# A change to a kernel

A Trainium2 kernel in Tile. Each change is traced through the code before it is run; then its result is given, and at the end why.

## The inputs

From the reference program:

~~~python
D_MODEL = 1024
BATCH = 1
SEQ = 2048
DEPTH = 2
HEAD_DIM = 64
Q_HEADS = 8
KV_HEADS = 2
GROUP = Q_HEADS // KV_HEADS
ATTN_WIDTH = Q_HEADS * HEAD_DIM
KV_WIDTH = KV_HEADS * HEAD_DIM
WINDOW = 128
BLOCK = 128
POOL_WIDTH = D_MODEL - ATTN_WIDTH
POOL_WINDOWS = (2, 4, 8, 16)
POOL_GROUPS = len(POOL_WINDOWS)
POOL_GC = POOL_WIDTH // POOL_GROUPS
EVEN_IN = ATTN_WIDTH + 2 * KV_WIDTH + ATTN_WIDTH + POOL_WIDTH + POOL_WIDTH
EVEN_MIX = ATTN_WIDTH + POOL_WIDTH
CONV_WIDTH = D_MODEL
CONV_K = 31
ODD_IN = 3 * CONV_WIDTH
EPS = 1e-6
NEG = -1e30
N_EVEN = (DEPTH + 1) // 2
N_ODD = DEPTH // 2
kernel_name = "hybrid_swa_pool_conformer_sandwich"
_drawn_inputs = setup_inputs
def setup_inputs(seed: int = 0) -> dict:
    key = jax.random.key(seed)
    ks = jax.random.split(key, 16)
    f32 = jnp.float32
    nrm = lambda k, shape, s: jax.random.normal(k, shape, f32) * s
    return {
        'x': nrm(ks[0], (BATCH, SEQ, D_MODEL), 1.0),
        'pre_norm': 1.0 + nrm(ks[1], (DEPTH, D_MODEL), 0.05),
        'post_norm': 1.0 + nrm(ks[2], (DEPTH, D_MODEL), 0.05),
        'a_w_in': nrm(ks[3], (N_EVEN, D_MODEL, EVEN_IN), D_MODEL ** -0.5),
        'a_sinks': nrm(ks[4], (N_EVEN, Q_HEADS), 0.5),
        'b_pool_w': nrm(ks[5], (N_EVEN, POOL_GROUPS, POOL_GC, POOL_GC), POOL_GC ** -0.5),
        'b_pool_scale': 1.0 + nrm(ks[6], (N_EVEN, POOL_WIDTH), 0.1),
        'ab_w_out': nrm(ks[7], (N_EVEN, EVEN_MIX, D_MODEL), EVEN_MIX ** -0.5),
        'c_w_in': nrm(ks[8], (N_ODD, D_MODEL, ODD_IN), D_MODEL ** -0.5),
        'c_dw_w': nrm(ks[9], (N_ODD, CONV_K, 1, CONV_WIDTH), CONV_K ** -0.5),
        'c_dw_b': nrm(ks[10], (N_ODD, CONV_WIDTH), 0.02),
        'c_ln_g': 1.0 + nrm(ks[11], (N_ODD, CONV_WIDTH), 0.05),
        'c_ln_b': nrm(ks[12], (N_ODD, CONV_WIDTH), 0.02),
        'c_w_out': nrm(ks[13], (N_ODD, CONV_WIDTH, D_MODEL), CONV_WIDTH ** -0.5),
    }
def setup_inputs(seed=0):
    import zlib
    import numpy as np
    out = dict(_drawn_inputs(seed))
    spreads = {}
    factors = {'a_sinks': 4.598, 'c_ln_b': 4.863}
    for name, (base, spread) in spreads.items():
        noise = np.random.default_rng([zlib.crc32(name.encode()), seed]).standard_normal(out[name].shape)
        drawn = base * np.exp(spread * noise) if base else spread * noise
        out[name] = __import__('jax').numpy.asarray(drawn.astype(out[name].dtype))
    for name, factor in factors.items():
        out[name] = (out[name] * factor).astype(out[name].dtype)
    return out
~~~

## The kernel

This version passes the check below. Parts that the changes do not touch are left out, as marked.

~~~python
import concourse.bass as bass
import concourse.tile as tile
from concourse import mybir
from concourse.masks import make_identity
F32 = mybir.dt.float32
F32R = mybir.dt.float32r
AF = mybir.ActivationFunctionType
ALU = mybir.AluOpType
PSUM = bass.MemoryType.PSUM
DRAM = bass.MemoryType.DRAM
P = 128
D = 1024
KT = D // P
S = 2048
TH = 1024
NH = S // TH
BL = 512
HB = 256
NB = TH // BL
PH = 8
SG = TH // PH
PB = PH // NB
EPS = 1e-6
CK = 31
HIST = CK - 1
NJ = (CK + PH - 1 + PH - 1) // PH
GPT = P // 16
WIN = (2, 4, 8, 16)
SLOT = 1056
DVE_CONV = (0, 1, 3, 5)
PE_CONV = tuple(i for i in range(KT) if i not in DVE_CONV)
POOL_ORDER = (("u", 3), ("g", 3), ("u", 2), ("g", 2), ("u", 1), ("g", 1), ("u", 0), ("g", 0))
CONV_ORDER = (0, 1, 2, 3, 4, 5, 6, 7)
SLOTS = {
# ... lines 35 to 37 left out
LAG = 1.5
MARGIN = 0.15
class Flow:
    def __init__(self):
        self.t = {"P": 0.0, "V": 0.0, "A": 0.0, "G": 0.0, "S": 0.0}
        self.dma = 0.0
        self.wrote = {}
        self.read = {}
        self.tasks = []
        self.seq = 0
    @staticmethod
    def keys(ap):
        row = list(ap.ap)[0][0]
        lo = ap.offset % row if row else ap.offset
        hi = lo + sum(abs(st) * (n - 1) for st, n in list(ap.ap)[1:])
        return [(ap.name, c) for c in range(lo // 256, hi // 256 + 1)]
# ... lines 54 to 84 left out
    def spawn(self, gen, prio):
        self.seq += 1
        task = [prio, self.seq, gen, 0.0]
        self.tasks.append(task)
        self.tasks.sort(key=lambda q: q[:2])
        return task
    def step(self, task):
        try:
            task[3] = next(task[2])
        except StopIteration:
            self.tasks.remove(task)
# ... lines 96 to 108 left out
    def pump(self):
        while self.once():
            pass
    def wait(self, cond):
        while not cond():
            if self.once():
                continue
            later = [q[3] for q in self.tasks if q[3] is not None and q[3] + MARGIN > self.t["P"]]
            later += [x - LAG for x in (self.t["V"], self.t["A"]) if x - LAG > self.t["P"] + 1e-6]
            if not later:
                raise RuntimeError("nothing can run")
            self.t["P"] = max(self.t["P"], min(later) + MARGIN) + 0.01
class Engine:
    def __init__(self, flow, key, obj):
        self.flow, self.key, self.obj = flow, key, obj
# ... lines 124 to 170 left out
def trunk_kernel(tc, a):
    nc = tc.nc
    flow = Flow()
    V, A, G, T, Q = (Engine(flow, k, e) for k, e in zip("VAGPS", (nc.vector, nc.scalar, nc.gpsimd, nc.tensor, nc.sync)))
    pools = []
    def pool(name, **kw):
        p = tc.tile_pool(name=name, bufs=1, **kw)
        pools.append(p)
        return p.__enter__()
    cp = pool("cp")
    sb = pool("sb")
    ps = pool("ps", space=PSUM)
# ... lines 183 to 187 left out
    shapes = {
        "t2": [P, BL], "wr": [P, KT, P], "wh": [P, KT, P], "wl": [P, KT, P], "xh": [P, BL], "xr": [P, BL], "ab": [P, 2, 2 * P],
        "st": [P, 6, 8], "ms": [P, 4], "rs": [P, 4], "rh": [P, 8],
    }
    def make(tag, cols, dt):
        avail[tag] -= 1
        count[0] += 1
        where = ps if tag in ("mm", "a0", "a1", "pt", "pv") else sb
        shape = [P, SLOT] if tag == "s4" else shapes.get(tag, [P, BL])
        t = where.tile(shape, dt, tag=tag, name=f"{tag}_{count[0]}", bufs=SLOTS[tag])
        owner[t.name] = tag
        if freed[tag]:
            at = freed[tag].pop(0)
            if tag != "s4":
                for c in range(8):
                    flow.read[(t.name, c)] = (at, "-")
        return t[:, :cols] if tag == "s4" else t
    def get(tag, cols=TH, dt=F32):
        while avail[tag] <= 0:
            yield None
        if tag in ("a0", "a1", "pt", "pv") and freed[tag]:
            at = freed[tag][0]
            while avail[tag] <= 0 or at + MARGIN > flow.t["P"]:
                yield at if avail[tag] > 0 else None
                if freed[tag]:
                    at = freed[tag][0]
        return make(tag, cols, dt)
    def grab(tag, cols=TH, dt=F32):
        flow.wait(lambda: avail[tag] > 0)
        return make(tag, cols, dt)
    def put(*tiles):
        for t in tiles:
            tag = owner.pop(t.name)
            at = 0.0
            for c in range(8):
                k = (t.name, c)
                at = max(at, flow.read.get(k, (0, 0))[0], flow.wrote.get(k, (0, 0))[0])
            freed[tag].append(at)
            freed[tag].sort()
            avail[tag] += 1
    def until(cond):
        while not cond():
            yield None
    def spread_tasks(gens, width, prio):
        live = [0]
        def run(g):
            yield from g
            live[0] -= 1
        for g in gens:
            yield from until(lambda: live[0] < width)
            live[0] += 1
            flow.spawn(run(g), prio)
        yield from until(lambda: live[0] == 0)
    def const(shape, name, src=None):
        t = cp.tile(shape, F32, tag=name, name=name)
        if src is not None:
            Q.dma_start(out=t, in_=src)
        return t
    def permuted(t):
        return t.rearrange("f (p s) -> f s p", p=PH)
    def natural(t):
        return t.rearrange("f (s p) -> f s p", p=PH)
    def cols(b):
        return slice(b * BL, (b + 1) * BL)
    x1 = [[dr.tile([KT, P, BL], F32, tag=f"x1_{h}_{b}", name=f"x1_{h}_{b}") for b in range(NB)] for h in range(NH)]
    wseq = []
# ... lines 254 to 262 left out
    def w_load(go):
        for n, (name, i) in enumerate(wseq):
            yield from until(lambda: len(go) >= min(n, NB))
            raw = yield from get("wr")
            wraw.append((name, i, raw, Q.dma_start(out=raw, in_=a[name][i])))
    def w_split():
        for n in range(len(wseq), 0, -1):
# ... lines 270 to 275 left out
            else:
                yield from until(lambda: n > KT or len(last) == KT * NB)
                wh = (yield from get("s4", TH, F32R)).rearrange("p (k f) -> p k f", k=KT)
                wl = (yield from get("s4", TH, F32R)).rearrange("p (k f) -> p k f", k=KT)
            yield A.activation(wh, raw, AF.Copy)
            V.tensor_tensor(out=wl, in0=raw, in1=wh.bitcast(F32), op=ALU.subtract)
            put(raw)
            wready.append((name, i, wh, wl))
    def take(name, i):
        flow.wait(lambda: wready)
        got = wready.pop(0)
        assert got[:2] == (name, i), (got[:2], name, i)
        return got[2:]
    def project(w, src, b, ready=None, part=slice(0, BL), order=tuple(range(KT))):
        wh, wl = w
        bank = grab("mm")
        out = bank[:, :part.stop - part.start]
        for k in order:
            if ready is not None:
                flow.wait(lambda: ready(k, b))
            hi, lo = (t[:, part] for t in src(k, b))
            T.matmul(out, wh[:, k, :], hi, start=k == order[0], stop=False)
            T.matmul(out, wh[:, k, :], lo, start=False, stop=False)
            T.matmul(out, wl[:, k, :], hi, start=False, stop=k == order[-1])
            flow.pump()
        return bank, flow.t["P"]
    def colstats(accs, eps, n=4):
        st = yield from get("pt")
        for c in range(n):
            for acc in accs:
                at = T.matmul(st[:, c:c + 1], acc[:, c * P:(c + 1) * P], ones[:, :1], start=acc is accs[0], stop=acc is accs[-1])
        put(*accs)
        yield at
        return (yield from root(st[:, :n], eps, st))
    def root(total, eps, st):
        n = total.shape[-1]
        ms = yield from get("ms")
        at = V.tensor_scalar(ms[:, :n], total, 1.0 / D, eps, op0=ALU.mult, op1=ALU.add)
        put(st)
        yield at
        rs = yield from get("rs")
        at = G.tensor_tensor(out=rs[:, :n], in0=ms[:, :n], in1=mhalf[:, :n], op=ALU.pow)
        put(ms)
        yield at
        rh = yield from get("rh", dt=F32R)
        at = V.tensor_copy(rh[:, :n], rs[:, :n])
        yield at
        at = V.tensor_tensor(out=rh[:, 4:4 + n], in0=rs[:, :n], in1=rh[:, :n].bitcast(F32), op=ALU.subtract)
        put(rs)
        yield at
        return rh
    def across(rh, n=4):
        bc = yield from get("pv")
        for c in range(n):
            for e in range(2):
                at = T.matmul(bc[:, c * P:(c + 1) * P], rh[:, 4 * e + c:4 * e + c + 1].broadcast_to([P, P]), identr, start=e == 0, stop=e == 1)
        put(rh)
        yield at
        return bc
    def spread(rh, tag="t2"):
        bc = yield from across(rh)
        t = yield from get(tag)
        at = A.activation(t, bc, AF.Copy)
        put(bc)
        yield at
        return t
    def sum_squares(box, src, lat=None):
        if box[0] is None:
            box[0] = yield from get("t2")
            yield A.activation(box[0], src, AF.Square)
        else:
            q = yield from get("t2")
            yield A.activation(q, src, AF.Square)
            V.tensor_tensor(out=box[0], in0=box[0], in1=q, op=ALU.add)
            put(q)
    def split(src, hi, lo, hv, lv, sv):
        yield A.activation(hv, sv, AF.Copy)
        V.tensor_tensor(out=lv, in0=sv, in1=hv.bitcast(F32), op=ALU.subtract)
    def x_stats(half, b):
        parts = yield from get("st")
        for c in range(4):
            for e in range(2):
# ... lines 358 to 363 left out
        at = V.tensor_tensor(out=tot, in0=parts[:, 0, :4], in1=parts[:, 1, :4], op=ALU.add)
# ... lines 365 to 367 left out
    def halves(t):
        return t[:, :BL], t[:, BL:]
    def pairs(tiles):
        return lambda k, b: halves(tiles[b][k])
    def wide(tiles):
        return lambda k, b: tuple(t[:, cols(b)] for t in tiles[k])
    def h_tile(layer, x, f, b, rb, hs, have, own):
        at = V.scalar_tensor_tensor(x, x, pre[:, layer, f:f + 1], rb, op0=ALU.mult, op1=ALU.mult)
        yield at
        t = yield from get("s4", TH, F32R)
        hs[b][f] = t
        hi, lo = halves(t)
        yield A.activation(hi, x, AF.Copy)
        V.tensor_tensor(out=lo, in0=x, in1=hi.bitcast(F32), op=ALU.subtract)
        have[b].add(f)
        if own:
            put(x)
    def h_load(layer, half, b, f, rb, hs, have):
        x = yield from get("xh")
        yield Q.dma_start(out=x, in_=a["xn"][half, b, f] if layer == 0 else x1[half][b][f])
        yield from h_tile(layer, x, f, b, rb, hs, have, True)
    rss = {}
    def early_stats(half):
        yield 60.0
        for b in range(NB):
            rss[half, b] = yield from x_stats(half, b)
    def prep(layer, half, hs, have, prio):
        for b in range(NB):
            key = (layer, half, b) if layer else (half, b)
            yield from until(lambda: key in rss)
            rb = yield from spread(rss[key])
            yield from spread_tasks([h_load(layer, half, b, f, rb, hs, have) for f in range(KT)], 2, prio)
            put(rb)
    def prep_first(b, hs, have, go):
        yield from until(lambda: len(go) == b)
        xt = []
        for j in range(KT // 2):
            t = yield from get("s4")
            at = Q.dma_start(out=t.rearrange("p (f t) -> p f t", f=2), in_=a["xn"][0, b, 2 * j:2 * j + 2].rearrange("f p t -> p f t"))
            xt += [(t[:, :BL], at), (t[:, BL:], at)]
        go.append(b)
        box = [None]
        def tile(f, x, at):
            yield at
            t = yield from get("s4", TH, F32R)
            hs[b][f] = t
            hi, lo = halves(t)
            yield A.activation(hi, x, AF.Copy, scale=pre[:, 0, f:f + 1])
            V.scalar_tensor_tensor(lo, x, pre[:, 0, f:f + 1], hi.bitcast(F32), op0=ALU.mult, op1=ALU.subtract)
            have[b].add(f)
        def squares(f, x, at):
            yield at
            yield from until(lambda: f in have[b])
            yield from sum_squares(box, x)
            if f % 2:
                put(xt[f - 1][0])
        flow.spawn(spread_tasks([tile(f, *x) for f, x in enumerate(xt)], 3, 1 + b), 1 + b)
        yield from spread_tasks([squares(f, *x) for f, x in enumerate(xt)], 1, 3 + b)
        yield flow.t["V"]
        rs = yield from colstats([box[0]], EPS)
        rb0[b] = yield from spread(rs, "xr")
    def scaled(bank, b):
        if b is None:
            return bank
        yield from until(lambda: b in rb0)
        t = yield from get("t2")
        yield V.tensor_tensor(out=t, in0=bank, in1=rb0[b], op=ALU.mult)
        put(bank)
        return t
    ident = const([P, P], "ident")
    make_identity(nc, ident)
    identr = cp.tile([P, P], F32R, tag="identr", name="identr")
    V.tensor_copy(identr, ident)
    ones = const([P, P], "ones")
    G.memset(ones, 1.0)
    mhalf = const([P, 4], "mhalf")
    G.memset(mhalf, -0.5)
    pre = const([P, 2, KT], "pre", a["pre"])
    hs, have = [{} for _ in range(NB)], [set() for _ in range(NB)]
    go = []
    rb0 = {}
    flow.spawn(w_load(go), 0)
    flow.spawn(w_split(), 0)
    for b in range(NB):
        flow.spawn(prep_first(b, hs, have, go), 1 + b)
    flow.wait(lambda: len(go) == NB)
    post = const([P, 2, KT], "post", a["post"])
    sinks = const([P, 8], "sinks", a["sinks"])
    nsink = const([P, 8], "nsink")
    icnt = const([P, 4, 16], "icnt", a["icnt"])
    pscale = const([P, 4], "pscale", a["pscale"])
    khc = [cp.tile([P, P], F32R, tag=f"khc{e}", name=f"khc{e}") for e in range(2)]
    klc = cp.tile([P, P], F32R, tag="klc", name="klc")
    vc = const([P, P], "vc")
    uc = const([P, 4, 16], "uc")
    dwn = const([P, len(DVE_CONV), CK], "dwn", a["dwn"])
    dwb = const([P, KT], "dwb", a["dwb"])
    dwbp = const([P, KT * GPT], "dwbp", a["dwbp"])
    lng = const([P, KT], "lng", a["lng"])
    lnb = const([P, KT], "lnb", a["lnb"])
    mask = const([P, 16], "mask", a["mask"])
    lng2 = const([P, KT], "lng2")
    lnb2 = const([P, KT], "lnb2")
    gc = const([P, len(DVE_CONV), HIST], "gc")
    gpc = const([P, len(PE_CONV), GPT, 4], "gpc")
    def constants():
        yield 30.0
        for t in (uc, gc, gpc):
            G.memset(t, 0.0)
        V.tensor_scalar(nsink, sinks, -1.0, None, op0=ALU.mult)
        V.tensor_scalar(dwb, dwb, 2.0, None, op0=ALU.mult)
        V.tensor_scalar(dwbp, dwbp, 2.0, None, op0=ALU.mult)
        V.tensor_scalar(lng2, lng, 0.5, None, op0=ALU.mult)
        V.tensor_scalar(lnb2, lnb, 0.5, None, op0=ALU.mult)
    flow.spawn(constants(), 1)
    def evac(bank, at, dst, box, sc=None):
        yield at
        if sc is None:
            A.activation(dst, bank, AF.Copy)
        else:
            yield from until(lambda: sc in rb0)
            V.tensor_tensor(out=dst, in0=bank, in1=rb0[sc], op=ALU.mult)
        put(bank)
        box[0] += 1
    def gate(z, at, out, box, sc=None):
        yield at
        z = yield from scaled(z, sc)
        th = yield from get("t2")
        yield A.activation(th, z, AF.Tanh, scale=0.5)
        V.scalar_tensor_tensor(out, th, 1.0, z, op0=ALU.add, op1=ALU.mult)
        put(th, z)
        box[0] += 1
    def put_mix(prod, mix, k, b, perm, done):
        if len(mix[k]) == 0:
            hi = yield from get("s4", TH, F32R)
            lo = yield from get("s4", TH, F32R)
            mix[k] += [hi, lo]
        hi, lo = mix[k]
        if perm:
            sl = slice(b * BL // PH, (b + 1) * BL // PH)
            hv, lv, pv = permuted(hi)[:, sl, :], permuted(lo)[:, sl, :], natural(prod)
        else:
            hv, lv, pv = hi[:, cols(b)], lo[:, cols(b)], prod
        yield A.activation(hv, pv, AF.Copy)
        V.tensor_tensor(out=lv, in0=pv, in1=hv.bitcast(F32), op=ALU.subtract)
        done.add((k, b))
    def rows(e):
        return slice(e * 64, (e + 1) * 64)
    def keys_done(bank, at, kh, kl, b, box, sc):
        yield at
        bank = yield from scaled(bank, sc)
        for e in range(2):
            A.activation(kh[e][rows(e), cols(b)], bank[rows(e), :], AF.Copy)
        for e in range(2):
            V.tensor_copy(kh[e][rows(1 - e), cols(b)], bank[rows(e), :])
        for e in range(2):
            V.tensor_tensor(out=kl[rows(e), cols(b)], in0=bank[rows(e), :], in1=kh[e][rows(e), cols(b)].bitcast(F32), op=ALU.subtract)
        put(bank)
        box[0] += 1
    def queries_done(bank, at, q, b, box, sc):
        yield at
        bank = yield from scaled(bank, sc)
        for e in range(2):
            at = A.activation(q[e][rows(e), cols(b)], bank[rows(e), :], AF.Copy)
        yield at
        for e in range(2):
            V.tensor_tensor(out=q[e][rows(1 - e), cols(b)], in0=bank[rows(e), :], in1=q[e][rows(e), cols(b)].bitcast(F32), op=ALU.subtract)
        put(bank)
        box[0] += 1
    def values_done(bank, at, v, b, box, sc):
        yield at
        vt = yield from scaled(bank, sc)
        if sc is None:
            vt = yield from get("t2")
            at = A.activation(vt, bank, AF.Copy)
            put(bank)
            yield at
        bk = yield from get("pt")
        for c in range(4):
            at = T.transpose(bk[:, c * P:(c + 1) * P], vt[:, c * P:(c + 1) * P], ident)
        put(vt)
        yield at
        A.activation(v[:, cols(b)], bk, AF.Copy)
        put(bk)
        box[0] += 1
    def w24(t):
        return t.rearrange("p (e b) -> p e b", e=2)
    def scores(half, i, q, sg, keys, v, mix, done, ready, ended):
        kh, kl = keys
        ab = yield from get("ab")
        yield Q.dma_start(out=ab, in_=a["abias"][:, 2 * i:2 * i + 2, :])
        left = [NB]
        for g4 in range(NB):
            yield from until(lambda: ready[0] > g4 and ready[1] >= NB)
            st = yield from get("st")
            rmax, nmx, sums, esk, den, rden = (st[:, j, :] for j in range(6))
            sc = []
            for _ in range(2):
                sc.append((yield from get("s4")))
            for b in range(4):
                blk = g4 * 4 + b
                alone = half == 0 and blk == 0
                c0 = P if alone else 0
                qs = slice(blk * P, (blk + 1) * P)
                bks = []
                for e in range(2):
                    bks.append((yield from get(f"a{e}")))
                for e in range(2):
                    def score(out, ks, hi, lo):
                        T.matmul(out, q[e][:, qs], hi[:, ks], start=True, stop=False)
                        return T.matmul(out, q[e][rows(e), qs], lo[rows(e), ks], start=False, stop=True)
                    bk = bks[e]
                    if blk > 0:
                        at = score(bk[:, :2 * P], slice((blk - 1) * P, (blk + 1) * P), kh[e], kl)
                    else:
                        if not alone:
                            score(bk[:, :P], slice(0, P), khc[e], klc)
                        at = score(bk[:, P:2 * P], slice(0, P), kh[e], kl)
                yield at
                for e in range(2):
                    so = sc[e][:, b * 2 * P + c0:(b + 1) * 2 * P]
                    at = V.tensor_tensor_reduce(
                        out=so, in0=bks[e][:, c0:2 * P], in1=ab[:, e, c0:], scale=0.125, scalar=-3.0e38,
                        op0=ALU.add, op1=ALU.max, accum_out=rmax[:, e * 4 + b:e * 4 + b + 1])
                    put(bks[e])
                yield at
            ns = nsink[:, 2 * i:2 * i + 2].unsqueeze(2).broadcast_to([P, 2, 4])
            sk = sinks[:, 2 * i:2 * i + 2].unsqueeze(2).broadcast_to([P, 2, 4])
            V.scalar_tensor_tensor(w24(nmx), w24(rmax), -1.0, ns, op0=ALU.mult, op1=ALU.min)
            V.tensor_tensor(out=w24(esk), in0=w24(nmx), in1=sk, op=ALU.add)
            flow.spawn(weighted(half, i, g4, st, sc, sg, v, mix, done, ready, left, (*q, sg), ended), 2)
        put(ab)
    def weighted(half, i, g4, st, sc, sg, v, mix, done, ready, left, own, ended):
        rmax, nmx, sums, esk, den, rden = (st[:, j, :] for j in range(6))
        yield flow.t["V"]
        for b in range(4):
            c0 = P if half == 0 and g4 == 0 and b == 0 else 0
            for e in range(2):
                so = sc[e][:, b * 2 * P + c0:(b + 1) * 2 * P]
                j = e * 4 + b
                at = A.activation(so, so, AF.Exp, bias=nmx[:, j:j + 1], scale=1.0, accum_out=sums[:, j:j + 1])
            yield flow.t["P"]
        yield A.activation(esk, esk, AF.Exp)
        V.tensor_tensor(out=den, in0=sums, in1=esk, op=ALU.add)
        at = V.reciprocal(rden, den)
        for b in range(4):
            c0 = P if half == 0 and g4 == 0 and b == 0 else 0
            for e in range(2):
                so = sc[e][:, b * 2 * P + c0:(b + 1) * 2 * P]
                j = e * 4 + b
                at = V.tensor_scalar(so, so, rden[:, j:j + 1], None, op0=ALU.mult)
            if b == 0:
                first = at
            yield flow.t["P"]
        put(st)
        yield first
        pv = yield from get("pv")
        for b in range(4):
            blk = g4 * 4 + b
            c0 = P if half == 0 and blk == 0 else 0
            pt = yield from get("pt")
            for e in range(2):
                for c in range(c0 // P, 2):
                    at = T.transpose(pt[:, (2 * e + c) * P:(2 * e + c + 1) * P], sc[e][:, (b * 2 + c) * P:(b * 2 + c + 1) * P], ident)
            yield at
            pe = yield from get("t2")
            if c0:
                for e in range(2):
                    at = A.activation(pe[:, (2 * e + 1) * P:(2 * e + 2) * P], pt[:, (2 * e + 1) * P:(2 * e + 2) * P], AF.Copy)
# ... lines 637 to 640 left out
            for e in range(2):
                for c in range(c0 // P, 2):
                    kb = blk - 1 + c
                    vt = vc if kb < 0 else v[:, kb * P:(kb + 1) * P]
                    at = T.matmul(pv[e * 64:(e + 1) * 64, b * P:(b + 1) * P], vt[:, rows(e)], pe[:, (2 * e + c) * P:(2 * e + c + 1) * P], start=c == c0 // P, stop=c == 1)
            put(pe)
        put(*sc)
        yield at
        yield from until(lambda: ready[2] > g4)
        prod = yield from get("t2")
        at = V.tensor_tensor(out=prod, in0=pv, in1=sg[:, cols(g4)], op=ALU.mult)
        put(pv)
        yield at
        yield from put_mix(prod, mix, i, g4, True, done)
        put(prod)
        left[0] -= 1
# ... lines 657 to 659 left out
    def pooling(half, g, u, sg, mix, done, ready):
        w = WIN[g]
        pw = yield from get("ab")
        Q.dma_start(out=pw[:, 0, :P], in_=a["poolw"][:, g, :])
        yield from until(lambda: ready[0][0] == NB)
        if half + 1 < NH:
            G.tensor_copy(uc[:, g, :], u[:, TH:])
        cur, width = u, 1
        while width < w:
            nxt = yield from get("s4", TH + 16)
            lo = 16 - (w - 2 * width)
            at = V.tensor_tensor(out=nxt[:, lo:], in0=cur[:, lo:], in1=cur[:, lo - width:TH + 16 - width], op=ALU.add)
            if cur is not u:
                put(cur)
            cur, width = nxt, 2 * width
            yield at
        pl = yield from get("s4")
        at = V.scalar_tensor_tensor(pl, cur[:, 16:], 1.0 / w, u[:, 16:], op0=ALU.mult, op1=ALU.subtract)
        if half == 0:
            V.tensor_tensor(out=pl[:, :16], in0=cur[:, 16:32], in1=icnt[:, g, :], op=ALU.mult)
            at = V.tensor_tensor(out=pl[:, :16], in0=pl[:, :16], in1=u[:, 16:32], op=ALU.subtract)
        put(cur, u)
        yield at
        bks = []
        for b in range(NB):
            bks.append((yield from get(f"a{b}")))
            at = T.matmul(bks[b], pw[:, 0, :P], pl[:, cols(b)], start=True, stop=True)
        put(pl, pw)
        yield at
        yield from until(lambda: ready[1][0] == NB)
        for b in range(NB):
            prod = yield from get("t2")
            at = V.scalar_tensor_tensor(prod, bks[b], pscale[:, g:g + 1], sg[:, cols(b)], op0=ALU.mult, op1=ALU.mult)
            put(bks[b])
            yield at
            yield from put_mix(prod, mix, 4 + g, b, True, done)
            put(prod)
        put(sg)
    def inproj0(half, hs, have):
        mix = [[] for _ in range(KT)]
        done = set()
        ended = [0]
        sc = [None if half else b for b in range(NB)]
        kh, kl = [grab("s4", TH, F32R) for _ in range(2)], grab("s4", TH, F32R)
        v = grab("s4")
        kr, vr = [0], [0]
        def release():
            yield from until(lambda: ended[0] == 4)
            if half + 1 < NH:
                for c, t in zip((*khc, klc), (*kh, kl)):
                    A.activation(c, t[:, TH - P:].bitcast(F32), AF.Copy)
                A.activation(vc, v[:, TH - P:], AF.Copy)
            put(*kh, kl, v)
        kv = [("k", 0), ("v", 0), ("k", 1), ("v", 1)] if half == 0 else [("k", 0), ("k", 1), ("v", 0), ("v", 1)]
        w = {}
        for n, (x, b) in enumerate(kv):
            if x not in w:
                w[x] = take("wa", 4 if x == "k" else 5)
            out = project(w[x], pairs(hs), b, lambda k, b: k in have[b])
            flow.spawn(keys_done(*out, kh, kl, b, kr, sc[b]) if x == "k" else values_done(*out, v, b, vr, sc[b]), 0)
            if b == NB - 1:
                put(*w[x])
        for i in range(4):
            flow.wait(lambda: ended[0] >= i - 1)
            q, sg = [grab("s4", TH, F32R) for _ in range(2)], grab("s4")
            qr, gr = [0], [0]
            class Ready:
                def __init__(self, qr, gr):
                    self.qr, self.gr = qr, gr
                def __getitem__(self, j):
                    return (self.qr[0] if kr[0] == NB else 0, vr[0], self.gr[0])[j]
            w = take("wa", i)
            flow.spawn(scores(half, i, q, sg, (kh, kl), v, mix, done, Ready(qr, gr), ended), 2)
            for b in range(NB):
                flow.spawn(queries_done(*project(w, pairs(hs), b), q, b, qr, sc[b]), 0)
            put(*w)
            w = take("wa", 6 + i)
            for b in range(NB):
                flow.spawn(gate(*project(w, pairs(hs), b), sg[:, cols(b)], gr, sc[b]), 0)
            put(*w)
        rd = {}
        for x, g in POOL_ORDER:
            w = take("wa", (10 if x == "u" else 14) + g)
            if x == "u":
                u, sg = grab("s4", TH + 16), grab("s4")
                rd[g] = [[0], [0], sg]
                G.tensor_copy(u[:, :16], uc[:, g, :])
# ... lines 747 to 749 left out
            else:
                for b in range(NB):
                    flow.spawn(gate(*project(w, pairs(hs), b), rd[g][2][:, cols(b)], rd[g][1], sc[b]), 0)
            put(*w)
        for h in hs:
# ... lines 755 to 759 left out
    def post_tile(layer, half, b, f, y, rb, box):
        xr = yield from get("xr")
        at = Q.dma_start(out=xr, in_=a["xp"][half, b, f] if layer == 0 else x1[half][b][f])
        V.scalar_tensor_tensor(y, y, post[:, layer, f:f + 1], rb, op0=ALU.mult, op1=ALU.mult)
        yield at
        at = V.tensor_tensor(out=y, in0=y, in1=xr, op=ALU.add)
        put(xr)
        yield at
        Q.dma_start(out=x1[half][b][f] if layer == 0 else a["out"][half, b, f], in_=y)
        if layer == 0:
            yield from sum_squares(box, y)
    def post_norm(layer, half, b, ys, acc, prio):
        rs = yield from colstats([acc], EPS * (4.0 if layer == 0 else 16.0))
        rb = yield from spread(rs)
        box = [None]
        for j in range(KT // 2):
            fs = (2 * j, 2 * j + 1)
            yield from spread_tasks([post_tile(layer, half, b, f, ys[f], rb, box) for f in fs], 2, prio)
            put(ys[2 * j])
        put(rb)
        if layer == 0:
            yield flow.t["V"]
            rss[1, half, b] = yield from colstats([box[0]], EPS)
    def out_done(bank, at, f, ys, box, n):
        yield at
        yield from until(lambda: len(ys) >= f)
        if f % 2 == 0:
            pair = yield from get("s4")
            ys += [pair[:, :BL], pair[:, BL:]]
        y = ys[f]
        A.activation(y, bank, AF.Copy)
        yield from sum_squares(box, bank)
        put(bank)
        n[0] += 1
# ... lines 794 to 811 left out
            def finish(b=b, ys=ys, box=box, n=n):
                yield from until(lambda: n[0] == KT)
                yield flow.t["V"]
                yield from post_norm(layer, half, b, ys, box[0], 1)
# ... lines 816 to 821 left out
    def last_done(bank, at, f, ys, box, n):
        yield at
        z = bank[:, :HB]
        if f == KT - 1:
            q = yield from get("t2")
            yield A.activation(q[:, :HB], z, AF.Square)
            box.append(q)
        A.activation(ys[f // 4][:, f % 4 * HB:(f % 4 + 1) * HB], z, AF.Copy, scale=post[:, 1, f:f + 1])
        if f < KT - 1:
            q = yield from get("t2")
            yield A.activation(q[:, :HB], z, AF.Square)
            if f == 0:
                box.append(q)
            else:
                V.tensor_tensor(out=box[0][:, :HB], in0=box[0][:, :HB], in1=q[:, :HB], op=ALU.add)
# ... lines 837 to 839 left out
    def last_norm(half, b, part, ys, xs, box, n):
        yield from until(lambda: n[0] == KT)
        bc = yield from across((yield from colstats(box, 16.0 * EPS, HB // P)), HB // P)
        rb = bc[:, :HB].unsqueeze(1).broadcast_to([P, 2, HB])
        for j in range(KT // 2):
            cs = slice(j % 2 * BL, (j % 2 + 1) * BL)
            y = ys[j // 2][:, cs]
            y2 = y.rearrange("p (f t) -> p f t", f=2)
            V.tensor_tensor(out=y2, in0=y2, in1=rb, op=ALU.mult)
            yield V.tensor_tensor(out=y, in0=y, in1=xs[j // 2][:, cs], op=ALU.add)
            Q.dma_start(out=a["out"][half, b, 2 * j:2 * j + 2, :, part].rearrange("f p t -> p f t"), in_=y2)
        put(bc, *ys, *xs)
    def last_block(half, b, src, ready):
        ws = []
        for c0 in range(0, BL, HB):
            part = slice(c0, c0 + HB)
            ys, xs = [grab("s4") for _ in range(2)], [grab("s4") for _ in range(2)]
            for j in range(2):
                Q.dma_start(out=xs[j].rearrange("p (f t) -> p f t", f=4), in_=x1[half][b][4 * j:4 * j + 4, :, part].rearrange("f p t -> p f t"))
            box, n = [], [0]
            for f in range(KT):
                if c0 == 0:
                    ws.append(take("wo1", f))
                flow.spawn(last_done(*project(ws[f], src, b, ready, part=part), f, ys, box, n), 0)
            flow.spawn(last_norm(half, b, part, ys, xs, box, n), 0)
        for w in ws:
            put(*w)
    def conv_dve(i, slot, gl, cfs, made):
        acc = []
        for _ in range(2):
            acc.append((yield from get("s4")))
        V.tensor_scalar(acc[0], gl[:, 0:TH], dwn[:, slot, 0:1], dwb[:, i:i + 1], op0=ALU.mult, op1=ALU.add)
        yield flow.t["P"]
        V.tensor_scalar(acc[1], gl[:, 1:1 + TH], dwn[:, slot, 1:2], None, op0=ALU.mult)
        for k in range(2, CK):
            yield flow.t["P"]
            r = acc[k % 2]
            V.scalar_tensor_tensor(r, gl[:, k:k + TH], dwn[:, slot, k:k + 1], r, op0=ALU.mult, op1=ALU.add)
        put(gl)
        cf = yield from get("s4")
        yield flow.t["P"]
        at = V.tensor_tensor(out=permuted(cf), in0=natural(acc[0]), in1=natural(acc[1]), op=ALU.add)
        put(*acc)
        yield at
        yield from add_conv(i, cf, cfs, made)
    def add_conv(i, cf, cfs, made):
        cfs[i] = cf
        made.append(cf)
        if len(made) == 2:
            cfs["sum"] = yield from get("s4")
            yield G.tensor_tensor(out=cfs["sum"], in0=made[0], in1=made[1], op=ALU.add)
        elif len(made) > 2:
            yield G.tensor_tensor(out=cfs["sum"], in0=cfs["sum"], in1=cf, op=ALU.add)
        cfs["n"] += 1
    def conv_pe(half, i, gl, cfs, made):
        g = yield from get("s4", GPT * (SG + 4))
        gv = g.rearrange("x (r s) -> x r s", r=GPT)
        G.tensor_copy(gv[:, :, 0:4], gpc[:, PE_CONV.index(i)])
        ab = yield from get("ab")
        wq = ab.rearrange("x e k -> x (e k)")[:, :GPT * NJ * PH].rearrange("x (r k) -> x r k", r=GPT)
        Q.dma_start(out=wq, in_=a["wq"][i])
        for r in range(GPT):
# ... lines 902 to 904 left out
        if half + 1 < NH:
            G.tensor_copy(gpc[:, PE_CONV.index(i)], gv[:, :, SG:])
        cf = yield from get("s4")
        ended = [0]
        def group(r, bk):
            tt = yield from get("s4", NJ * P)
            tv = tt.rearrange("x (j c p) -> x j c p", j=NJ, c=16)
            yield V.tensor_tensor(
                out=tv, in0=mask.unsqueeze(1).unsqueeze(3).broadcast_to([P, NJ, 16, PH]),
                in1=wq[:, r, :].rearrange("x (j p) -> x j p", j=NJ).unsqueeze(2).broadcast_to([P, NJ, 16, PH]), op=ALU.mult)
            for j in range(NJ):
                at = T.matmul(bk[:, (r % 4) * SG:(r % 4 + 1) * SG], tt[:, j * P:(j + 1) * P], gv[:, r, 4 - j:4 - j + SG], start=j == 0, stop=j == NJ - 1)
            put(tt)
            ended[0] = at
        for o in range(2):
            bk = yield from get(f"a{o}")
            yield from spread_tasks([group(o * 4 + r4, bk) for r4 in range(4)], 2, 2)
            yield ended[0]
            co = yield from get("t2")
            for r4 in range(4):
                r = o * 4 + r4
                at = A.activation(co[:, r4 * SG:(r4 + 1) * SG], bk[:, r4 * SG:(r4 + 1) * SG], AF.Identity, bias=dwbp[:, i * GPT + r:i * GPT + r + 1], scale=1.0)
            put(bk)
            yield at
            for r4 in range(4):
                r = o * 4 + r4
                at = Q.dma_start(out=cf[16 * r:16 * (r + 1), :].rearrange("c (q s) -> c q s", q=PH), in_=co[:, r4 * SG:(r4 + 1) * SG])
            put(co)
        put(g, ab)
        yield at
        yield from add_conv(i, cf, cfs, made)
    def tanh_of(bank, at, ths, b):
        yield at
        th = yield from get("t2")
        A.activation(th, bank, AF.Tanh, scale=0.5)
        put(bank)
        ths[b] = th
    def glu(bank, at, ths, b, gv, n):
        yield at
        yield from until(lambda: b in ths)
        th = ths[b]
        at = V.scalar_tensor_tensor(
            gv[:, b * PB:(b + 1) * PB, :], th.rearrange("f (p s) -> f p s", p=PB), 1.0,
            bank.rearrange("f (p s) -> f p s", p=PB), op0=ALU.add, op1=ALU.mult)
        put(th, bank)
        n[0] = at
        n[1] += 1
    def after_glu(half, i, gl, n, cfs, made):
        yield from until(lambda: n[1] == NB)
        yield n[0]
        if i in DVE_CONV:
            slot = DVE_CONV.index(i)
            if half + 1 < NH:
                G.tensor_copy(gc[:, slot, :], gl[:, TH:])
            flow.spawn(conv_dve(i, slot, gl, cfs, made), 4)
        else:
            flow.spawn(conv_pe(half, i, gl, cfs, made), 2)
    def norm_block(b, cfs, rbs):
        yield from until(lambda: cfs["n"] == KT)
        yield flow.t["G"]
        mean = yield from get(f"a{b}")
        yield T.matmul(mean, ones, cfs["sum"][:, cols(b)], start=True, stop=True)
        box = [None]
        def one(k):
            c = cfs[k][:, cols(b)]
            yield V.scalar_tensor_tensor(c, mean, -1.0 / D, c, op0=ALU.mult, op1=ALU.add)
            yield from sum_squares(box, c)
        yield from spread_tasks([one(k) for k in range(KT)], 2, 1 + b)
        put(mean)
        yield flow.t["V"]
        rs = yield from colstats([box[0]], 4.0 * EPS)
        rbs[b] = yield from spread(rs)
    def apply(k, b, cfs, rbs, sgs, ready, mix, done, left):
        yield from until(lambda: b in rbs and ready[k, b][0])
        c = cfs[k][:, cols(b)]
        yield V.tensor_tensor(out=c, in0=c, in1=rbs[b], op=ALU.mult)
        th = yield from get("t2")
        A.activation(th, c, AF.Tanh, bias=lnb2[:, k:k + 1], scale=lng2[:, k:k + 1])
        yield A.activation(c, c, AF.Identity, bias=lnb[:, k:k + 1], scale=lng[:, k:k + 1])
        V.scalar_tensor_tensor(c, th, 1.0, c, op0=ALU.add, op1=ALU.mult)
        put(th)
        g = sgs[k // 2, b]
        yield V.tensor_tensor(out=c, in0=c, in1=halves(g)[k % 2], op=ALU.mult)
        t = yield from get("s4", TH, F32R)
        mix[b][k] = t
        hi, lo = halves(t)
        yield A.activation(hi, c, AF.Copy)
        V.tensor_tensor(out=lo, in0=c, in1=hi.bitcast(F32), op=ALU.subtract)
        done.add((k, b))
        for tile, key in ((g, (k // 2, b)), (cfs[k], k)):
            left[key] = left.get(key, 0) + 1
            if left[key] == 2:
                put(tile)
    def norms(cfs, rbs, sgs, ready, mix, done):
        left = {}
        def block(b):
            yield from norm_block(b, cfs, rbs)
            yield from spread_tasks([apply(k, b, cfs, rbs, sgs, ready, mix, done, left) for k in range(KT)], 3, 1 + b)
            put(rbs[b])
        for b in range(NB):
            flow.spawn(block(b), 1 + b)
        yield from until(lambda: len(rbs) == NB)
        put(cfs["sum"])
    def inproj1(half, hs, have):
        cfs = {"n": 0}
        made = []
        mix = [{} for _ in range(NB)]
        done = set() if half + 1 < NH else last
        for i in CONV_ORDER:
# ... lines 1014 to 1018 left out
            dve = i in DVE_CONV
            gl = grab("s4", TH + HIST if dve else TH)
            if dve:
                G.tensor_copy(gl[:, :HIST], gc[:, DVE_CONV.index(i), :])
# ... lines 1023 to 1028 left out
            put(*w)
            flow.spawn(after_glu(half, i, gl, n, cfs, made), 1)
        rbs, sgs, ready = {}, {}, {(k, b): [0] for k in range(KT) for b in range(NB)}
        flow.spawn(norms(cfs, rbs, sgs, ready, mix, done), 1)
        for k in range(KT):
            w = take("wc", 16 + k)
            for b in range(NB):
                if k % 2 == 0:
                    sgs[k // 2, b] = grab("s4")
                flow.spawn(gate(*project(w, pairs(hs), b), halves(sgs[k // 2, b])[k % 2], ready[k, b]), 0)
            put(*w)
# ... lines 1040 to 1058 left out
def _tiles(w):
    k, f = w.shape
    return w.reshape(k // P, P, f // P, P).transpose(2, 1, 0, 3)
def kernel(**inputs):
# ... lines 1063 to 1065 left out
    def vec(v):
        return v.reshape(-1, P).T
# ... lines 1068 to 1086 left out
    consts = {
        "abias": (-8.0 * slopes[None, :, None] * dist[:, None, :]).astype(np.float32),
        "icnt": np.broadcast_to(np.stack([1.0 / np.minimum(t + 1, w) for w in WIN])[None], (P, 4, 16)).astype(np.float32),
        "mask": np.repeat(np.eye(16, dtype=np.float32), PH, axis=0),
    }
    dwb = inputs["c_dw_b"][0]
    arrays = {
# ... lines 1094 to 1101 left out
        "wo1": _tiles(inputs["c_w_out"][0]),
        "sinks": np.broadcast_to(inputs["a_sinks"][0][pair][None], (P, 8)),
        "poolw": inputs["b_pool_w"][0].transpose(1, 0, 2),
        "pscale": vec(inputs["b_pool_scale"][0]),
# ... lines 1106 to 1112 left out
    }
    nc = bacc.Bacc("TRN2", target_bir_lowering=False, num_devices=1)
    feeds, aps = {}, {}
    for name, v in arrays.items():
        v = np.ascontiguousarray(v)
        feeds[f"in_{name}"] = v
        aps[name] = nc.dram_tensor(f"in_{name}", v.shape, mybir.dt.from_np(v.dtype), kind="ExternalInput").ap()
    aps["out"] = nc.dram_tensor("out_y", (NH, NB, KT, P, BL), F32, kind="ExternalOutput").ap()
# ... lines 1121 to 1128 left out
~~~

## The check

Each version is built for the chip and then run in the instruction-level simulator with its race detector on. The run must end, and the outputs must be finite and agree with the reference within bounds. A version can fail by a data race, a semaphore race, a deadlock, NaN or inf, wrong values, a read of memory that it has not written, or a refusal by the build. The simulator fills memory that was never written with NaN and refuses most reads of bytes that still belong to an earlier tile. Tile gives a tile its slot at its first write; tiles of one tag take their slots in the order in which the code first writes them, while other ready work may be reordered; a deadlock over slots is found when the kernel is built.

## Change 1, to the kernel above

~~~diff
--- before.py
+++ after.py
@@ -569,28 +569,25 @@
                 alone = half == 0 and blk == 0
                 c0 = P if alone else 0
                 qs = slice(blk * P, (blk + 1) * P)
-                bks = []
-                for e in range(2):
-                    bks.append((yield from get(f"a{e}")))
+                bank = yield from get(f"a{b % 2}")
                 for e in range(2):
                     def score(out, ks, hi, lo):
                         T.matmul(out, q[e][:, qs], hi[:, ks], start=True, stop=False)
                         return T.matmul(out, q[e][rows(e), qs], lo[rows(e), ks], start=False, stop=True)
-                    bk = bks[e]
+                    bk = bank[:, e * 2 * P:(e + 1) * 2 * P]
                     if blk > 0:
-                        at = score(bk[:, :2 * P], slice((blk - 1) * P, (blk + 1) * P), kh[e], kl)
+                        at = score(bk, slice((blk - 1) * P, (blk + 1) * P), kh[e], kl)
                     else:
                         if not alone:
                             score(bk[:, :P], slice(0, P), khc[e], klc)
-                        at = score(bk[:, P:2 * P], slice(0, P), kh[e], kl)
+                        at = score(bk[:, P:], slice(0, P), kh[e], kl)
                 yield at
                 for e in range(2):
                     so = sc[e][:, b * 2 * P + c0:(b + 1) * 2 * P]
                     at = V.tensor_tensor_reduce(
-                        out=so, in0=bks[e][:, c0:2 * P], in1=ab[:, e, c0:], scale=0.125, scalar=-3.0e38,
+                        out=so, in0=bank[:, e * 2 * P + c0:(e + 1) * 2 * P], in1=ab[:, e, c0:], scale=0.125, scalar=-3.0e38,
                         op0=ALU.add, op1=ALU.max, accum_out=rmax[:, e * 4 + b:e * 4 + b + 1])
-                    put(bks[e])
-                yield at
+                put(bank)
             ns = nsink[:, 2 * i:2 * i + 2].unsqueeze(2).broadcast_to([P, 2, 4])
             sk = sinks[:, 2 * i:2 * i + 2].unsqueeze(2).broadcast_to([P, 2, 4])
             V.scalar_tensor_tensor(w24(nmx), w24(rmax), -1.0, ns, op0=ALU.mult, op1=ALU.min)
~~~

### Trace

1. The diff is one hunk in `scores`, with these alterations.
- The two gets of `a0` and `a1` per block become `bank = yield from get(f"a{b % 2}")`: one PSUM tile [128, 512] fp32 per block, tag alternating with b.
- `bk` becomes columns e·256 to (e+1)·256 of that tile. The score outputs are `bk`, `bk[:, :P]` and `bk[:, P:]`.
- The reduce's `in0` becomes `bank[:, e*256 + c0 : (e+1)*256]`.
- One `put(bank)` replaces two puts, and the `yield at` after the reduces is removed.

2. Space and indices. [128, 512] fp32 is 2048 bytes per partition, one bank. Head e=0 uses bytes 0–1023 and e=1 uses bytes 1024–2047. No tag or shape is new. For `alone` (half 0, blk 0, c0=128), e=0 writes columns 128:256 and reads 128:256, and e=1 writes 384:512 and reads 256+128=384 to 512. For half 1, blk 0, e=1 writes 256:384 and 384:512 and reads 256:512. For blk 7 (g4=1, b=3, tag a1), each head writes and reads its 256 columns. The widths match `so` and `ab[:, e, c0:]`, and every column read is written first.

3. Accumulation groups. Do two groups with `start=True` in one bank destroy each other? The Trainium skill, PSUM — Partial Sum Buffer, states that a first matmul clears the written-bits over the bank for the quadrants it writes, and leaves the data. The damage falls only on a group still open. For blk 3 the sequence is: start on 0:256, accumulate on 0:256, start on 256:512, accumulate on 256:512. The e=0 group is complete before the e=1 start. For half 1, blk 0 there are four groups at 0:128, 128:256, 256:384 and 384:512, each a start followed at once by its accumulate. No `yield` lies inside `for e in range(2)`, and the tile belongs to this task until `put`, so nothing else writes the bank in between. The finished sums stay readable with their bits clear.

4. Operands of the matmuls. The first is `T.matmul(out, q[e][:, qs], hi[:, ks], start=True, ...)`: K=128 from partition 0, M=128. The second is `T.matmul(out, q[e][rows(e), qs], lo[rows(e), ks], start=False, stop=True)`: K=64, with operands at partitions 0–63 for e=0 and 64–127 for e=1. The Trainium skill, TensorE: Matmul & The Clock Gate, takes the row tile position from the start partition of the operands. The e=0 correction is therefore row tile 0 and the e=1 correction is row tile 64. The new output offsets, bytes 512, 1024 and 1536, are fp32-aligned and stay inside the bank.

5. Do two different row tiles now write one bank? Before the change, `a0` received only K=128 matmuls and row tile 0, and `a1` only K=128 matmuls and row tile 64. After it, for half 0, i=0, blk 0, the tile in `a0` receives:
- M1: K=128, columns 128:256
- M2: rows 0–63, columns 128:256
- M3: K=128, columns 384:512
- M4: rows 64–127, columns 384:512

All four write 128 output partitions, so all four quadrants. M2 and M4 are disjoint row tiles of the 64-row mode in the same bank and quadrants. The PSUM page states that different row tiles may not access one bank at the same time, that software must synchronise them, and that different columns of one bank and quadrant still collide.

6. What orders M2 before M4? Tile gives two TensorE instructions queue order only, and that is not enough across row tiles of one tiling mode that write the same bank and quadrant; such writes need their own PSUM tiles, or a wait or an explicit drain between them. The passing code had this through `bks[0]` and `bks[1]`, and the diff removes it. No other engine touches the bank between M2 and M4, because both reduces come after `yield at`, so no semaphore chain through VectorE lies between them. The `yield` only steers the Python trace order.

7. Does M3 close the gap? The tensor page gives matmuls program order in start and in end, and describes matmuls of different row groups as overlapping. M3 occupies all 128 rows, shares rows with both neighbours, and is issued between them. On silicon it may well hold M4 back until M2 has streamed. That is not a wait, however: the page gives no statement that an intervening full-array matmul completes an earlier row-tile write, and the code puts no semaphore there. The pair M2/M4 is left with queue order alone, in the one case where queue order is declared insufficient. The same pair recurs in every block: 8 blocks × 4 values of i × 2 halves = 64 tiles.

8. TensorE against VectorE. The reduce for e=0 reads bytes 0–1023 while M3 and M4 write 1024–2047 of the same bank. Tile serialises same-bank pairs of two engines within a tensor, and both reduces are traced after M4, so they follow it. The next tile in the slot is first written after this tile's release, which depends on both reduces. Each reduce has one PSUM input, with `ab` in SBUF. This suspicion closes.

9. The removed `yield at`. It was no hardware wait; it let other tasks trace before the next block. Now b=0 puts `a0` and goes straight to `get("a1")`, which yields by itself while `avail[tag] <= 0` or the freed time is ahead. `put(bank)` comes after both reduces are traced, so the model never hands out a slot whose readers are untraced. After b=3, `nmx` reads `rmax` on VectorE directly behind the reduces; that is a tracked read-after-write on `st`, since `accum_out` is an operand.

10. Slots. A `scores` task now holds one of `a0`/`a1` at a time rather than both. While it holds one it requests nothing else, so it cannot join a cycle with `pooling`, which holds `a0` while requesting `a1`. The tile is first written directly after its `get` returns, with no yield between, so creation and first write keep the same order per tag. `SLOTS` (lines 35 to 37) and `once` are left out; demand on these tags only falls.

11. Weighing. Indices, accumulation bits, cross-engine order and slots all close, so values would be right if the run completed. The one open fault is M2 and M4 writing one bank from row tiles 0 and 64 with no semaphore between them, first met at half 0, i=0, blk 0, and present on every schedule. The uncertainty is M3, which could count as separating them, in which case the version would pass. The forecast is a PSUM bank conflict reported as a data race.

Verdict before the run: it fails with a data race (chance of passing: 42 in 100).

### Result

The version failed with a data race.

~~~text
PsumBankConflict: PSUM bank conflict (core 0): PE WRITE(a0_94_501) and the earlier PE WRITE(a0_94_501) both use PSUM bank 6, partitions 0-31, and nothing orders them: the earlier instruction is PE instruction #166 and engine PE is only synchronized with PE instructions through #152. PSUM collision: two Tensor Engine matmuls from different row tiles (stationary operands at SBUF partitions 0 and 64, tiling mode 64x128) write the same PSUM bank quadrant (partitions 0-127 and 0-127) without ordering. The PE array runs different row tiles of one tiling mode concurrently; on trn2 this is NRT error 1004 (PSUM_COLLISION) at 4 or more fp32 columns per matmul and silently wrong sums at 1-2 columns.
Prior Instruction I-503 :  PE Matmult out=[dt.float32@a0_94_501_set+128:[[512, 128], [1, 128]]] in=[dt.float32r@s4_13_137_set:[[1056, 64], [1, 128]], dt.float32r@s4_67_377_set:[[1056, 64], [1, 128]]] start_tensor_calc=False stop_tensor_calc=True tile_size=(64, 128) tile_position=(0, 0) 
Current Instruction I-505 :  PE Matmult out=[dt.float32@a0_94_501_set+384:[[512, 128], [1, 128]]] in=[dt.float32r@s4_13_137_set+67584:[[1056, 64], [1, 128]], dt.float32r@s4_68_378_set+67584:[[1056, 64], [1, 128]]] start_tensor_calc=False stop_tensor_calc=True tile_size=(64, 128) tile_position=(64, 0)  update:S[PE_49]+=16
~~~

## Trying a fix

Steps 5 to 7 found it: I-503 (PE #166, offset 128) is M2, I-505 (offset 384) is M4, and M3 is no wait. A repair can order M4 behind M2 inside the shared bank; reducing head 0 before head 1's matmuls does so through VectorE.

~~~diff
--- before.py
+++ after.py
@@ -582,6 +582,5 @@
                             score(bk[:, :P], slice(0, P), khc[e], klc)
                         at = score(bk[:, P:], slice(0, P), kh[e], kl)
-                yield at
-                for e in range(2):
+                    yield at
                     so = sc[e][:, b * 2 * P + c0:(b + 1) * 2 * P]
                     at = V.tensor_tensor_reduce(
~~~

The reduce of head 0 waits for M2, and Tile's same-bank rule makes M3 wait for that reduce although the columns differ, so M4 follows M2 through a semaphore chain. One bank per block stays. The new risk is that this rule is narrower than described, which would show as a TensorE against VectorE conflict. The task holds its bank across one more yield but requests nothing meanwhile, so slots should hold. Chance of passing: 86 in 100.

The patched version passed the check.

The pass confirms that the added order satisfies the checker and that the slots hold; the patched version was not run on a chip. The patch cures the fault: M3, and M4 behind it in the queue, now wait for head 0's reduce, which waits for M2. One bank per block and the alternating tags stay. Given up is tracing both heads' matmuls of a block before its first reduce.

## Why change 1 failed

The rule stands in the message and in the Trainium skill, PSUM — Partial Sum Buffer: different row tiles of one tiling mode must not write one bank quadrant without synchronisation, whatever the columns. Before the change, `bks` gave each head, and so each row tile, its own bank.

On a chip such a collision gives status 1004 at these widths, but whether the intervening full-array matmul keeps the pair apart there is not run.

The trace in hindsight. Steps 5 and 6 decided it: they named M2 and M4 in the `a0` tile of the first block. Step 7's count of 8 × 4 × 2 = 64 tiles holds. Step 4 has a slip without effect: byte 512 is no new output offset, since the code before the change already wrote `bk[:, P:2 * P]` there; only 1024 and 1536 are new.

The result settles the doubt of steps 7 and 11 for the checker only: M3 does not separate the pair there. Step 10, and the patch's expectation that the slots hold, rested partly on the left-out `SLOTS` and `once`. The shared bank with alternating tags stays in the patched version, which agrees with steps 3 and 8, and the patch relies on step 8's same-bank rule. Step 3's remark that no `yield` lies inside `for e in range(2)` does not carry over, since the patch puts one there; the tile still belongs to the task until `put(bank)`. The `yield at` of step 9 that followed both reduces stays removed.

To carry over. When a change merges matmul outputs that had separate PSUM tiles into one bank, list the start partition and row count of each matmul's operands and the quadrants of its output: two writers from different row tiles of one tiling mode that write the same bank quadrant need separate banks, or a wait or an explicit drain between them, even at disjoint columns; the checker does not take a full-array matmul between them as ordering.
